# A change to a kernel

A Trainium2 kernel in Tile. Each change is traced through the code before it is run; then its result is given, and at the end why.

## The inputs

From the reference program:

~~~python
D_MODEL = 1024
BATCH = 1
SEQ = 512
DEPTH = 2
A_HEADS = 4
A_KDIM = 128
A_VDIM = 128
A_CHUNK = 64
B_GROUPS = 4
B_GDIM = 128
B_CHUNK = 128
C_QHEADS = 8
C_KVHEADS = 2
C_HDIM = 64
C_WINDOW = 128
C_BLOCK = 128
ROPE_THETA = 500000.0
ROPE_DIM = C_HDIM // 4
N_BRANCH = 3
D_FF = 4 * D_MODEL
EPS = 1e-6
A_KW = A_HEADS * A_KDIM
A_VW = A_HEADS * A_VDIM
B_W = B_GROUPS * B_GDIM
C_QW = C_QHEADS * C_HDIM
C_KVW = C_KVHEADS * C_HDIM
BRANCH_W = A_VW
SPLIT_SIZES = (A_KW, A_VW, A_KW, A_KW, A_VW, B_W, B_W, C_QW, C_KVW, C_KVW, N_BRANCH * D_MODEL)
D_IN = sum(SPLIT_SIZES)
kernel_name = 'hybrid_hgrn2_gmlp_swa_encoder'
_drawn_inputs = setup_inputs
def setup_inputs(seed: int = 0) -> dict:
    key = jax.random.key(seed)
    ks = jax.random.split(key, 14)
    f32 = jnp.float32
    def nrm(k, shape, scale):
        return jax.random.normal(k, shape, f32) * scale
    return {
        'x': nrm(ks[0], (BATCH, SEQ, D_MODEL), 1.0),
        'w_in': nrm(ks[1], (DEPTH, D_MODEL, D_IN), D_MODEL ** -0.5),
        'ln1': 1.0 + nrm(ks[2], (DEPTH, D_MODEL), 0.02),
        'lb_logits': nrm(ks[3], (DEPTH, 2, A_KW), 0.5),
        'a_norm': 1.0 + nrm(ks[4], (DEPTH, A_VDIM), 0.02),
        'w_s': nrm(ks[5], (DEPTH, B_GROUPS, B_CHUNK, B_CHUNK), B_CHUNK ** -0.5),
        'b_s': 1.0 + nrm(ks[6], (DEPTH, B_GROUPS, B_CHUNK), 0.1),
        'sink': nrm(ks[7], (DEPTH, C_QHEADS), 0.5),
        'w_br': nrm(ks[8], (DEPTH, N_BRANCH, BRANCH_W, D_MODEL), BRANCH_W ** -0.5),
        'w_out': nrm(ks[9], (DEPTH, D_MODEL, D_MODEL), D_MODEL ** -0.5),
        'ln2': 1.0 + nrm(ks[10], (DEPTH, D_MODEL), 0.02),
        'w_up': nrm(ks[11], (DEPTH, D_MODEL, D_FF), D_MODEL ** -0.5),
        'w_down': nrm(ks[12], (DEPTH, D_FF, D_MODEL), D_FF ** -0.5),
        'final_norm': 1.0 + nrm(ks[13], (D_MODEL,), 0.02),
    }
def setup_inputs(seed=0):
    import zlib
    import numpy as np
    out = dict(_drawn_inputs(seed))
    spreads = {}
    factors = {}
    for name, (base, spread) in spreads.items():
        noise = np.random.default_rng([zlib.crc32(name.encode()), seed]).standard_normal(out[name].shape)
        drawn = base * np.exp(spread * noise) if base else spread * noise
        out[name] = jnp.asarray(drawn.astype(out[name].dtype))
    for name, factor in factors.items():
        out[name] = (out[name] * factor).astype(out[name].dtype)
    return out
~~~

## The kernel

This version passes the check below. Parts that the changes do not touch are left out, as marked.

~~~python
import contextlib
import math
import numpy as np
import concourse.bass as bass
from concourse import mybir
F32 = mybir.dt.float32
F32R = mybir.dt.float32r
U8 = mybir.dt.uint8
AF = mybir.ActivationFunctionType
ALU = mybir.AluOpType
P = 128
S = 512
D = 1024
KT = D // P
# ... lines 15 to 17 left out
CW = 1024
# ... lines 19 to 22 left out
A_Q, A_I, A_FF, A_FB, A_G, B_U, B_V = [i * 512 for i in range(7)]
C_Q, C_K, C_V, G_Z = 3584, 4096, 4224, 4352
def ap_of(t, off, dims):
    return bass.AP(tensor=t.tensor, offset=t.offset + off, ap=[t.ap[0]] + dims)
def pairs(t, off=0):
    return ap_of(t, off, [[1, S // 2], [S // 2, 2]])
def by_two(pt):
    return pt.rearrange("p (a b) -> p a b", b=2)
def natural(t):
    return t.rearrange("p (a b) -> p a b", a=2)
def sorted_(pt):
    return ap_of(pt, 0, [[1, 2], [2, S // 2]])
def _chunk_keys():
    res = []
# ... lines 37 to 48 stand in the diff
        for qd in range(4):
            res += [(l, "up", qd, q, i) for q in range(4) for i in range(2)]
# ... lines 51 to 57 stand in the diff
    ctr = [0]
    pools = []
    def pool(**kw):
        p = tc.tile_pool(**kw)
        pools.append(p)
        return p.__enter__()
    cst = pool(name="cst", bufs=1)
    sb = pool(name="sb", bufs=1)
    pad = pool(name="pad", bufs=1)
    ps = pool(name="ps", bufs=4, space=bass.MemoryType.PSUM)
    dram = pool(name="dram", bufs=1, space=bass.MemoryType.DRAM)
    SLOTS = {"x": 16, "l": 8, "l2": 4, "tv": 8, "rb": 1, "jk": 1,
# ... lines 70 to 76 stand in the diff
    BANKS = {"m": 2, "a": 2, "c": 2, "s": 2}
    GROUPS = (("m", "m", "c", "c"), ("a", "a", "s", "s"))
    WR, WB, NZ, NCT, NSM = 3, 3, 3, 4, 3
    WQ = {"t3": 4, "b21": 2, "b22": 2}
    def nm(s):
        ctr[0] += 1
        return f"{s}_{ctr[0]}"
    def T(tag, name, dt=F32):
        where = part[HOME[tag]] if tag in HOME else sb
        return where.tile([P, S], dt, tag=tag, bufs=SLOTS[tag], name=nm(name))
# ... lines 87 to 106 left out
    def PT(tag, name):
        return ps.tile([P, S], F32, tag="p_" + tag, bufs=BANKS[tag], name=nm(name))
    boost = [False]
    def hp():
        return tc.high_priority() if boost[0] else contextlib.nullcontext()
    class later:
        def __init__(self, n):
            self.n = n
        def __enter__(self):
            tc.cur_priority += self.n
        def __exit__(self, *e):
            tc.cur_priority -= self.n
# ... lines 119 to 123 left out
    with hp():
# ... lines 125 to 128 left out
    wp = PT("s", "warm")
    for _ in range(10):
        nc.tensor.matmul(wp.rearrange("p (a b) -> p a b", a=4), warm, ap_of(warm, 0, [[0, 4], [1, P]]), start=True, stop=True)
# ... lines 132 to 148 left out
    def wload(*key):
        if key in ready:
            return ready.pop(key)
        with hp():
            raw = sb.tile([P, CW], F32, tag="wr", bufs=WR, name=nm("wr"))
            with tc.issue_after(last_u[0].ins) if key[:3] == (0, "f", 1) else contextlib.nullcontext():
                last_w[0] = nc.sync.dma_start(raw, ws[CHUNK[key]])
            return wsplit(raw, CHUNK[key] if key[1:] in SUMMED else None)
    def W(tag):
        return part["wt" if tag == "t3" else "wq"].tile([P, CW], F32, tag=tag, bufs=WQ[tag], name=nm(tag))
    class Unit:
        def __init__(self, *key, behind=None):
            self.key, self.t, self.behind = key, {}, behind
        def chunk(self, q, i):
            return ws[CHUNK[self.key + (q, i)]]
        def load(self, what):
            q = {"b11": 0, "t3": 1, "b22": 2, "b21": 3}[what]
            tag = what if what != "b11" else "t3" if self.key[1] == "un" else "wr"
            ts = self.t[what] = []
            for i in range(2):
                t = W(tag) if tag != "wr" else sb.tile([P, CW], F32, tag="wr", bufs=WR, name=nm("wr"))
                with hp(), tc.issue_after(self.behind[0].ins) if self.behind and what == "t3" else contextlib.nullcontext():
                    d = nc.sync.dma_start(t, self.chunk(q, i))
                    if self.key == (0, "un", 0):
                        last_u[0] = d
                ts.append(t)
            if what == "t3":
                self.add("t3", 2)
        def add(self, what, q):
            with hp():
                for i in range(2):
                    with tc.issue_after(self.behind[0].ins) if self.behind else contextlib.nullcontext():
                        nc.gpsimd.dma_start(self.t[what][i], self.chunk(q, i), accum_op=ALU.add)
    def whl():
        return (sb.tile([P, CW], F32R, tag="wh", bufs=WB, name=nm("wh")),
                sb.tile([P, CW], F32R, tag="wl", bufs=WB, name=nm("wl")))
    cast_i, sub_i, halves_i, third = [None], [None], [None], [None]
    def wsplit(raw, chunk=None):
        hi, lo = whl()
        cast_i[0] = nc.scalar.copy(hi, raw)
        if chunk is not None:
            nc.scalar.activation(lo, hi.bitcast(F32), AF.Copy, scale=-1.0)
            nc.gpsimd.dma_start(lo, ws[chunk].bitcast(F32R), accum_op=ALU.add)
            return hi, lo
        sub_i[0] = nc.vector.tensor_tensor(lo, raw, hi.bitcast(F32), ALU.subtract)
        return hi, lo
    def mm3(pt, whi, wlo, xhi, xlo, first, last):
        o, xh, xl = by_two(pt), pairs(xhi), pairs(xlo)
        nc.tensor.matmul(o, whi, xh, start=first, stop=False)
        nc.tensor.matmul(o, whi, xl, start=False, stop=False)
        return nc.tensor.matmul(o, wlo, xh, start=False, stop=last)
    def proj_part(xs, pt, w, ks):
        hi, lo = w
# ... lines 202 to 205 left out
    def proj(xs, name, *key, bank="m"):
        return proj_w(xs, name, wload(*key), bank=bank, late=key[1:] in SUMMED)
    def proj_w(xs, name, w, koff=0, bank="m", late=False):
        hi, lo = w
        pt = PT(bank, name)
        if late:
            o = by_two(pt)
            for k, x in enumerate(xs):
                for y in x:
                    nc.tensor.matmul(o, hi[:, k * P:(k + 1) * P], pairs(y), start=k == 0 and y is x[0], stop=False)
            for k, x in enumerate(xs):
                nc.tensor.matmul(o, lo[:, k * P:(k + 1) * P], pairs(x[0]), start=False, stop=k == len(xs) - 1)
            return pt
        for k, x in enumerate(xs):
            c = slice((koff + k) * P, (koff + k + 1) * P)
            mm3(pt, hi[:, c], lo[:, c], x[0], x[1], k == 0, k == len(xs) - 1)
        return pt
    def proj_four(xs, name, *key):
        pts = [PT(tag, name) for tag in ("m", "m", "a", "a")]
        for i in range(4):
            hi, lo = wload(*key, i)
# ... lines 227 to 232 left out
    def proj_tok(xs, name, key, group, mid=None):
        pts = [PT(tag, name) for tag in GROUPS[group]]
        nk = len(xs)
        for i in range(nk // 2):
            hi, lo = wload(*key, i)
            for k2 in range(2):
                k = 2 * i + k2
                h, l_ = pairs(hi, k2 * S), pairs(lo, k2 * S)
                turned = mid() if mid and k == nk // 2 - 1 else None
                for t in range(4):
                    tt = slice(t * P, (t + 1) * P)
                    xh, xl = xs[k][0][:, tt], xs[k][1][:, tt]
# ... lines 245 to 250 left out
    def split(src, hi, lo, scale=None):
        if scale is None:
            halves_i[0] = nc.scalar.copy(hi, src)
            return nc.vector.tensor_tensor(lo, src, hi.bitcast(F32), ALU.subtract)
        else:
            nc.scalar.activation(hi, src, AF.Copy, scale=scale)
            return nc.vector.scalar_tensor_tensor(lo, src, scale, hi.bitcast(F32), ALU.mult, ALU.subtract)
# ... lines 258 to 265 left out
        pt = PT("s", "bc")
# ... lines 267 to 271 left out
    def norm_feat(l, xf, xrows):
        n = Norm()
        n.xs, n.xf = [], xf
        n.xs.append(x0_first)
        for k in range(1, KT):
            hi, lo = T("x", "xh", F32R), T("x", "xl", F32R)
# ... lines 278 to 289 left out
    def norm_tok(which, l, xr, put=None, unit=1.0):
        n = Norm()
        n.xs, n.xf = [None] * KT, [None] * KT
# ... lines 293 to 296 left out
        def turn(fl, ts, banks="ssss"):
            w = len(ts) * P
            c0 = ts[0] * P
            for d in range(4 * fl, 4 * fl + 4):
# ... lines 301 to 313 left out
                parts = [x[:, c0:c0 + w] for x in n.xs[d]]
# ... lines 315 to 322 left out
        n.add, n.turn, n.end = add, turn, end
        return n
    def norm_rows(n):
        pt = bcast(n.rc)
        n.rb = T("rb", "rb")
        nc.scalar.copy(n.rb, pt)
    HT = 2 * P
# ... lines 330 to 345 left out
    def left_x(n):
        res = []
# ... lines 348 to 356 left out
    def block_products(unit, chain, product, on, nxt=None, order=(1, 7, 6, 2, 5, 4, 3), between=None, inner=None, ahead={}, apart=False, marks=(), apart_sums=False):
# ... lines 358 to 419 left out
    def by_token(hs):
        def product(n, pt, p, ks, hl, start):
            t = slice(p * P, (p + 1) * P)
            for k in ks:
                xh, xl = hs[k][n]
                c = (k % 2) * S
                o, h, l_ = by_two(pt), pairs(hl[0], c), pairs(hl[1], c)
                nc.tensor.matmul(o, xh[:, t], h, start=start and k == 0, stop=False, skip_group_check=True)
                nc.tensor.matmul(o, xl[:, t], h, start=False, stop=False, skip_group_check=True)
                i = nc.tensor.matmul(o, xh[:, t], l_, start=False, stop=k == 3, skip_group_check=True)
            return i
        return product
# ... lines 432 to 443 left out
    def up(unit, nxt, xo, between=None, ahead={}):
# ... lines 445 to 447 left out
        def product(n, pt, p, ks, hl, start):
            for k in ks:
                xh, xl = (ap_of(x, 0, [[1, P], [P, 2]]) for x in xo[k][n])
# ... lines 451 to 465 left out
        def half(which, p, src):
            hi, lo = first[p] if which == 1 else fresh()
# ... lines 468 to 545 left out
    waiting, at_copy = [], [None]
    def a_gates(l, h, z2, lbs):
# ... lines 548 to 567 left out
        else:
# ... lines 569 to 590 left out
            if h == 0:
                waiting.append(logs)
# ... lines 593 to 595 left out
    def a_head(l, h, ex, q, vt, oa):
        at = part["br"].tile([P, 4, P], F32, tag="at", bufs=2, name=nm("at"))
# ... lines 598 to 618 left out
        for li, L in enumerate(LEVELS):
            nb = 256 // L
            def turns(t, gap):
                def cols(c0, w):
# ... lines 623 to 627 left out
            if L < 32:
                kt_ = T("a", "kt")
                nc.scalar.copy(kt_.rearrange("p (b h i) -> p b h i", b=nb, h=2), ap_of(ex, 0, [[2 * L, nb], [2 * S + L, 2], [1, L]]))
# ... lines 631 to 645 left out
            for o_ap, i_, istep in ((ap_of(ex, X, [[Y + L - X, 2]] + d), PP + 1, R - PP - 1), (ap_of(qq, 0, [[S + L, 2]] + d), R + 1, PP - R - 1)):
                nc.vector.tensor_tensor(o_ap, o_ap, ap_of(ex, i_, [[istep, 2]] + z), ALU.mult)
            nc.vector.tensor_tensor(ap_of(ex, R, [[2 * S, 2], [1, nb]]), ap_of(ex, R, [[2 * S, 2], [2, nb]]), ap_of(ex, R + 1, [[2 * S, 2], [2, nb]]), ALU.mult)
# ... lines 649 to 651 left out
        for dr, (ko, qo) in enumerate(((0, P), (P, 0))):
            pt = PT("a", "kT")
# ... lines 654 to 657 left out
            ps_ = PT("a", "stp")
# ... lines 659 to 666 left out
            sts.append(st_)
            qds.append(qq[:, 1 - dr, qo:qo + W3])
            yield
        po = PT("a", "av")
        for tt in range(4):
            c = slice(tt * P, (tt + 1) * P)
            parts = [(at[:, tt], vt[tt][:, h * P:(h + 1) * P])]
            if tt > 0:
                parts.append((qds[0][:, (tt - 1) * P:tt * P], sts[0][:, tt - 1]))
            if tt < 3:
                parts.append((qds[1][:, c], sts[1][:, tt]))
            for i, (w_, m_) in enumerate(parts):
                nc.tensor.matmul(po[:, c], w_, m_, start=i == 0, stop=i == len(parts) - 1)
        sq = T("jk", "asq")
        ss = SM("ss", 4)
        for tt in range(4):
            c = slice(tt * P, (tt + 1) * P)
# ... lines 684 to 687 left out
        nc.vector.tensor_tensor(o.rearrange("p (a b) -> p a b", a=4), po.rearrange("p (a b) -> p a b", a=4), ap_of(rc, 0, [[1, 4], [0, P]]), ALU.mult)
        pt = PT("a", "oT")
        for tt in range(4):
            c = slice(tt * P, (tt + 1) * P)
            nc.tensor.transpose(pt[:, c], o[:, c], id_t)
        on = T("l", "on")
        nc.scalar.activation(on, pt, AF.Copy, scale=anorm_ap(l))
        oa.append(on)
        yield
    def steps(run, n):
        for _ in range(n):
            with hp():
                next(run)
    def overlap(run, tail, side, between):
        for i in range(len(LEVELS)):
            steps(run, 1)
            if i < 4:
                steps(tail, 1)
            if i:
                next(side, None)
# ... lines 708 to 713 left out
    def x_load(k):
        t = T("l", "x")
        with hp():
            nc.sync.dma_start(t, xT[:, k])
        x0.append(t)
    x0.append(x0v_t[:, 58:])
    x0_first = T("x", "xh", F32R), T("x", "xl", F32R)
    with hp():
        nc.scalar.activation(x0_first[0], x0[0], AF.Copy, scale=ln_ap("ln1", 0, 0))
    raw, hi, lo = sb.tile([P, CW], F32, tag="wr", bufs=WR, name=nm("wr")), *whl()
    for i in range(2):
        c = slice(i * S, (i + 1) * S)
        nc.sync.dma_start(raw[:, c], ws[CHUNK[(0, "bu", 0)], :, c])
        if i == 0:
            with hp():
                for j in range(2):
                    h = slice(j * HT, (j + 1) * HT)
                    nc.scalar.copy(hi[:, h], raw[:, h])
                nc.vector.scalar_tensor_tensor(x0_first[1], x0[0], ln_ap("ln1", 0, 0), x0_first[0].bitcast(F32), ALU.mult, ALU.subtract)
                nc.vector.tensor_tensor(lo[:, c], raw[:, c], hi[:, c].bitcast(F32), ALU.subtract)
        else:
            split(raw[:, c], hi[:, c], lo[:, c])
    ready[(0, "bu", 0)] = hi, lo
    x_load(1)
    ready[(0, "bu", 1)] = wload(0, "bu", 1)
    for k in range(2, KT):
        x_load(k)
    for key in ((0, "bu", 2), (0, "bu", 3), (0, "f", 0, 0), (0, "f", 0, 1), (0, "q", 0)):
        raw = W({"bu": "t3", "f": "b21", "q": "b22"}[key[1]])
        nc.sync.dma_start(raw, ws[CHUNK[key]])
        ready[key] = wsplit(raw)
    for i in range(8):
        t = T("tv", "xt")
        nc.sync.dma_start(t, xt[:, i // 2, (i % 2) * S:(i % 2 + 1) * S])
        x0r.append(t)
    id_t = const(ident, [P, P], name="id_t")
    n1 = norm_feat(0, x0, x0r)
# ... lines 751 to 758 stand in the diff
        def evac(pt, tag, name):
            t = T(tag, name)
            with hp():
                nc.vector.tensor_tensor(natural(t), sorted_(pt), natural(n1.rb), ALU.mult)
            return t
        def a_ffb(h):
            z2 = Z2("z2") if h else None
            parts = [z2[:, d] if h else T("zt", "z2") for d in range(2)]
            for d in range(2):
                pt = proj(xs, f'f{h}', l, 'f', h, d)
                with hp():
                    nc.vector.tensor_tensor(natural(parts[d]), sorted_(pt), natural(n1.rb), ALU.mult)
            return a_gates(l, h, z2 if h else parts, lbs)
        def gates_0():
            return a_ffb(0), evac(proj(xs, "q", l, "q", 0), "l", "q")
        def project_0():
            pts = [proj(xs, "f0", l, "f", 0, d, bank="c") for d in range(2)]
            norm_rows(n1)
            z2 = [evac(pt, "zt", "z2") for pt in pts]
            return z2, proj(xs, "q", l, "q", 0, bank="s")
        def evac_0(z2, pt):
            return z2, evac(pt, "l", "q")
        def gelu2(z, after=None):
            sq = T("jk", "gs")
            nc.scalar.activation(sq, z, AF.Square, scale=math.sqrt(GA))
            nc.vector.scalar_tensor_tensor(sq, sq, 1.0, z, ALU.add, ALU.mult)
            with tc.issue_after(after.ins) if after else contextlib.nullcontext():
                nc.scalar.activation(sq, sq, AF.Tanh, scale=GC)
            nc.vector.scalar_tensor_tensor(z, sq, 1.0, z, ALU.add, ALU.mult)
            return z
        def project_bu():
            if l:
                norm_rows(n1)
            pts = proj_four(xs, "bu", l, "bu")
            if l == 0:
                head_0.extend(project_0())
            return [evac(pt, "l2", "bu") for pt in pts]
# ... lines 796 to 798 left out
        hx = left_x(n1)
        if l == 0:
            head_0 = evac_0(*head_0)
        if l == 0:
            unit = Unit(l, "un", 0)
            for what in ("b11", "t3", "b21", "b22"):
                unit.load(what)
# ... lines 806 to 813 left out
        def on_tok(which, p, pt):
            A, V = nc.scalar, nc.vector
            lo_, hi_ = slice(p, p + 1), slice(2 + p, 3 + p)
            if which == "P12":
                vt[p] = T("tv", "vt")
                A.activation(vt[p], pt, AF.Copy, scale=rc[:, lo_])
            elif which == "P16":
                vt[2 + p] = T("tv", "vt")
                A.activation(vt[2 + p], pt, AF.Copy, scale=rc[:, hi_])
            elif which == "P7":
                bv[2 + p] = T("tv", "bv")
                A.activation(bv[2 + p], pt, AF.Copy, scale=sc[:, 10 + p:11 + p])
# ... lines 826 to 829 left out
            else:
                bv[p] = T("tv", "bv")
                A.activation(bv[p], pt, AF.Copy, scale=sc[:, 8 + p:9 + p])
        def on_gate(i):
            w = {}
            def keep(z, t, fl):
                nc.scalar.dma_start(thd[:, i * 4 + t, fl * S:(fl + 1) * S], z)
            def on(which, p, pt):
                A, V = nc.scalar, nc.vector
                if which in ("P16", "P7"):
                    w[which, p] = T("zt", "zt")
                    A.copy(w[which, p], pt)
                elif which in ("P12", "P1653"):
                    z, fl = T("zt", "zt"), int(which == "P1653")
                    A.activation(z, pt, AF.Tanh, scale=sc[:, 4 * fl + p:4 * fl + p + 1])
                    keep(z, p, fl)
                else:
                    z = w.pop(({"P165": "P7", "P74": "P16"}[which], p))
                    V.tensor_tensor(z, z, pt, ALU.add)
                    t, fl, c = {"P165": (2 + p, 1, 6 + p), "P74": (2 + p, 0, 2 + p)}[which]
                    A.activation(z, z, AF.Tanh, scale=sc[:, c:c + 1])
                    keep(z, t, fl)
            return on
        early = 1 if l else None
        def first_u():
# ... lines 855 to 864 stand in the diff
        end("G")
        end("wq")
        end("wt")
        begin("Y1")
        begin("br")
        if l == 0:
            amask_t = cst.tile([P, 5 * 32], U8, name="amask_t")
            am = T("a", "am")[:, 0:5 * 32]
            nc.sync.dma_start(am, amask)
# ... lines 874 to 884 left out
        run = a_head(l, 0, *head_0, vt, oa)
        steps(run, len(LEVELS))
        for i in range(4):
            gelu2(bu[i])
        for t in range(4):
            v = gelu2(bv[t], third[0] if l and t == 3 else None)
            st = SM("bn", 6)
            nc.vector.bn_stats(st, v)
            mv = SM("mv", 2)
            nc.vector.bn_aggr(mv, st)
            rs = SM("lr", 1)
            nc.vector.tensor_scalar(rs, mv[:, 1:2], 4 * EPS, None, ALU.add)
            nc.gpsimd.tensor_tensor(rs, rs, mhalf_t[:, 0:1], ALU.pow)
# ... lines 898 to 904 stand in the diff
            bb = ap_of(bsb_t, g * P, [[0, 4], [1, P]])
            nc.vector.tensor_tensor(y.rearrange("p (a b) -> p a b", a=4), pt.rearrange("p (a b) -> p a b", a=4), bb, ALU.add)
            nc.vector.scalar_tensor_tensor(bu[g], y, 0.5, bu[g], ALU.mult, ALU.mult)
            yb.append(bu[g])
        def y_split(ys, tag):
            res = []
            for y in ys:
                hi, lo = T(tag, "yh", F32R), T(tag, "yl", F32R)
                split(y, hi, lo)
# ... lines 914 to 934 stand in the diff
                nc.scalar.activation(th, z, AF.Tanh, scale=0.5)
            nc.vector.scalar_tensor_tensor(z, th, 1.0, z, ALU.add, ALU.mult)
        for t, view in ((cos_t, natural), (sin_t, sorted_)):
            nc.vector.tensor_tensor(view(t), view(t), natural(n1.rb), ALU.mult)
        def rot(pt, name):
            sh, z = T("g", "sh"), T("ch", name)
            with hp():
                nc.vector.stream_shuffle(sh, pt, list(range(8, 16)) + list(range(8)) + list(range(16, 32)))
                nc.vector.tensor_tensor(natural(z), sorted_(pt), natural(cos_t), ALU.mult)
            nc.vector.tensor_tensor(sh, sh, sin_t, ALU.mult)
            nc.vector.tensor_tensor(natural(z), natural(z), sorted_(sh), ALU.add)
            return z
        def project(h):
            return a_ffb(h), evac(proj(xs, "q", l, "q", h), "q", "q")
        def head(h, gq, between={}):
            nonlocal run
            nxt = a_head(l, h, *gq, vt, oa)
            overlap(nxt, run, banded, between)
            run = nxt
        head_1 = project(1)
        lo64, hi64 = slice(0, 64), slice(64, 128)
        ckp = proj(xs, "ck", l, "ck")
        ck = rot(ckp, "ck")
        cvT = evac(proj(xs, "cv", l, "cv"), "ch", "cv")
        k2 = [T("tv", "k2", F32R), T("tv", "k2", F32R)]
        klz = [T("tv", "kl", F32R), T("tv", "kl", F32R)]
        for g, r in enumerate((lo64, hi64)):
            nc.scalar.copy(k2[g][lo64], ck[r])
            nc.scalar.copy(k2[g][hi64], ck[r])
            nc.gpsimd.memset(klz[g][hi64 if g == 0 else lo64].bitcast(F32), 0.0)
            nc.vector.tensor_tensor(klz[g][r], ck[r], k2[g][r].bitcast(F32), ALU.subtract)
        cv = T("ch", "cvt")
        def turn_v():
            pt = PT("c", "vT")
            for n in range(4):
                nc.tensor.transpose(pt[:, n * P:(n + 1) * P], cvT[:, n * P:(n + 1) * P], id_t)
            nc.scalar.copy(cv, pt)
        def c_q(j):
            z = rot(proj(xs, "cq", l, "cq", j), "cq")
            qs = [T("ch", "q2", F32R), T("ch", "q2", F32R)]
            for h, (r, o) in enumerate(((lo64, hi64), (hi64, lo64))):
                with tc.issue_after(at_copy[0].ins) if j == 0 else contextlib.nullcontext():
# ... lines 977 to 980 left out
        def c_scores(j, n, qs):
# ... lines 982 to 984 left out
            mx, sums, es = SM("mx", 2), SM("su", 2), SM("es", 2)
            Ps = []
            for h in range(2):
                hd = j * 2 + h
                t = slice(n * P, (n + 1) * P)
                pt = PT("c", "sc")
                o = by_two(pt[:, :nk])
                for i, kk in enumerate((k2[h], klz[h])):
                    nc.tensor.matmul(o, qs[h][:, t], ap_of(kk, lo_ * P, [[1, nk // 2], [nk // 2, 2]]), start=i == 0, stop=i == 1)
                s = CT("sc")
                nc.vector.tensor_tensor_reduce(natural(s[:, :nk]), ap_of(pt, 0, [[1, 2], [2, nk // 2]]), natural(cmask_t[:, mo:mo + nk]), -0.125, snk_t[:, l * 8 + hd:l * 8 + hd + 1], ALU.add, ALU.min, mx[:, h:h + 1])
                Ps.append(s)
            for h in range(2):
                nc.scalar.activation(Ps[h][:, :nk], Ps[h][:, :nk], AF.Exp, scale=-1.0, bias=mx[:, h:h + 1], accum_out=sums[:, h:h + 1])
            nc.vector.tensor_tensor(es, mx, snk_t[:, l * 8 + 2 * j:l * 8 + 2 * j + 2], ALU.subtract)
# ... lines 1000 to 1002 left out
            for h in range(2):
                if h == 0:
                    nc.vector.tensor_scalar(Ps[h][:, :nk], Ps[h][:, :nk], es[:, h:h + 1], None, ALU.mult)
                else:
                    nc.scalar.activation(Ps[h][:, :nk], Ps[h][:, :nk], AF.Copy, scale=es[:, h:h + 1])
            return j, n, lo_, hi_ - lo_, Ps
        def c_out(j, n, lo_, nb, Ps):
            if n == 0:
                yc.append(T("l", "yc"))
            pT = part["br"].tile([P, 3, 2, P], F32, tag="pT", bufs=1, name=nm("pT"))
            for h in range(2):
                pt = PT("s", "pT")
                for b in range(nb):
                    c = slice(b * P, (b + 1) * P)
                    nc.tensor.transpose(pt[:, c], Ps[h][:, c], id_t)
                nc.scalar.copy(pT[:, :nb, h], pt[:, :nb * P].rearrange("p (a b) -> p a b", a=nb))
            po = PT("s", "po")
            TOGETHER.append(([], False))
            for b in range(nb):
                kb = (lo_ + b) * P
                for h, r in enumerate((lo64, hi64)):
                    i = nc.tensor.matmul(po[r, 0:P], cv[:, kb + h * 64:kb + (h + 1) * 64], pT[:, b, h], start=b == 0, stop=b == nb - 1, tile_position=(0, h * 64), skip_group_check=True)
                    TOGETHER[-1][0].append(i.ins.name)
            nc.scalar.copy(yc[j][:, n * P:(n + 1) * P], po[:, 0:P])
        def gates(tag, i, fl):
            res = []
            for t in range(4):
                z = T(tag, "th")
                nc.gpsimd.dma_start(z, thd[:, i * 4 + t, fl * S:(fl + 1) * S])
                res.append(z)
            return res
# ... lines 1034 to 1040 stand in the diff
                for n in range(4):
                    cur = c_scores(j, n, qs)
                    if (j, n) == (0, 0):
                        turn_v()
                    if n == 1 and j < 3:
                        nxt = c_q(j + 1)
                    if prev is not None:
                        c_out(*prev)
                    prev = cur
                    yield
# ... lines 1051 to 1073 stand in the diff
                        kept.append(T("l", "mC"))
                    m = th[t] if fl else kept[t]
                    with hp():
                        i = nc.vector.scalar_tensor_tensor(m, th[t], 1.0, pts[t], ALU.add, ALU.mult)
                    if fl == 0:
# ... lines 1079 to 1084 stand in the diff
            with tc.issue_after(first_c.ins):
                nc.vector.scalar_tensor_tensor(oa[h], oa[h], 0.5, sg[h], ALU.mult, ALU.mult)
                split(oa[h], hi, lo)
            ys.append((hi, lo))
        end("br")
        begin("Y2")
        mcs = []
        def turn_sum(fl):
            for d in range(4 * fl, 4 * fl + 4):
                pt = PT("s" if fl else "c", "mT")
                for t in range(4):
                    tp = nc.tensor.transpose(pt[:, t * P:(t + 1) * P], mcs[fl][t][:, (d % 4) * P:(d % 4 + 1) * P], id_t)
# ... lines 1097 to 1116 stand in the diff
                    with tc.issue_after(summed[0].ins) if fl and t > 1 else contextlib.nullcontext():
                        nc.vector.scalar_tensor_tensor(th[t], th[t], 1.0, pts[t], ALU.add, ALU.mult)
                    nc.vector.tensor_tensor(mc[t], mc[t], th[t], ALU.add)
            mcs.append(mc)
            if fl == 0:
                turn_sum(0)
        xr = [[T("l", "xr"), T("l", "xr")] for _ in range(4)]
        def residual():
            for fl in range(2):
                for t in range(4):
                    with tc.issue_after(last_w[0].ins):
                        nc.gpsimd.dma_start(xr[t][fl], xsrc[:, t, fl * S:(fl + 1) * S])
        xf, xo, xb, xa = [None] * KT, [{} for _ in range(4)], [None] * 4, [None] * 4
        Z4("xf")
        def put_x(d, src, g):
            V = nc.vector
            t = xf[d] = Z() if d < 4 else T("h", "xf")
            nc.scalar.activation(t, src, AF.Copy, scale=g)
            if d < 4:
                p1 = T("l2", "x1", F32R).rearrange("p (a b) -> p a b", a=2)
                split(t[:, 0:HT], p1[:, 0], p1[:, 1])
                xo[d][1] = p1[:, 0], p1[:, 1]
                b_ = xb[d] = T("tv", "xb", F32R), T("tv", "xb", F32R)
                sd = T("rb", "sd")[:, 0:HT]
                V.tensor_tensor(sd, t[:, 0:HT], t[:, HT:], ALU.subtract)
                xo[d][7] = two(b_, 0)
                split(sd, *xo[d][7])
            else:
                d -= 4
                sa = xa[d] = T("h", "sa")
                V.tensor_tensor(sa[:, 0:HT], t[:, HT:], xf[d][:, HT:], ALU.subtract)
                V.scalar_tensor_tensor(sa[:, HT:], sa[:, 0:HT], -1.0, xf[d][:, 0:HT], ALU.mult, ALU.subtract)
                a_ = T("x", "xh", F32R), T("x", "xl", F32R)
                split(sa, *a_)
                xo[d][5], xo[d][6] = two(a_, 0), two(a_, 1)
        def rest_of_x():
            for d in range(4):
                v_ = T("x", "xh", F32R), T("x", "xl", F32R)
                split(xf[d + 4], *v_)
                xo[d][2], xo[d][4] = two(v_, 0), two(v_, 1)
        def last_of_x():
            with tc.issue_after(sub_i[0].ins):
                for d in range(4):
                    sd = T("h", "sd")[:, 0:HT]
                    nc.vector.scalar_tensor_tensor(sd, xf[d + 4][:, 0:HT], -1.0, xa[d][:, HT:], ALU.mult, ALU.subtract)
                    xo[d][3] = two(xb[d], 1)
                    split(sd, *xo[d][3])
        n2 = norm_tok("ln2", l, xr, put_x)
        for fl in range(2):
            pts = proj_tok(ms, "wo", (l, "wo", fl), fl, None if fl else lambda: (residual(), turn_sum(1))[1])
            for t in range(4):
                with hp():
                    nc.vector.scalar_tensor_tensor(xr[t][fl], pts[t], 0.5, xr[t][fl], ALU.mult, ALU.add)
                    n2.add(t, fl)
            if fl == 0:
                with hp():
# ... lines 1173 to 1178 left out
        unit = Unit(l, "up", 0, behind=last_m)
        for what in ("b11", "t3", "b21", "b22"):
            unit.load(what)
        def rest_of_norm(mm):
            with hp():
                with tc.issue_after(mm.ins):
# ... lines 1185 to 1189 left out
        n1 = norm_tok("ln1", l + 1, xr, None, 1.0 / math.sqrt(D) if last else 1.0)
        fn_t, held = [], []
        def finish(ts):
            n = len(ts)
            ss = SM("s4", 4)[:, 0:n]
            nc.vector.scalar_tensor_tensor(ss, ap_of(n1.ss, 2 * ts[0], [[2, n]]), EPS, ap_of(n1.ss, 2 * ts[0] + 1, [[2, n]]), ALU.add, ALU.add)
# ... lines 1196 to 1198 left out
        def scaled(ts, rc):
            for i, t in enumerate(ts):
                nc.scalar.activation(xr[t][0], xr[t][0], AF.Copy, scale=rc[:, i:i + 1])
# ... lines 1202 to 1205 left out
        def done(t, fl):
# ... lines 1207 to 1209 left out
            if last:
                if fl == 0:
                    nc.vector.tensor_tensor(xr[t][0], xr[t][0], fn_t[0], ALU.mult)
                if (t, fl) == (0, 1):
                    held.append(finish((0,)))
                elif (t, fl) == (1, 1):
                    with tc.issue_after(sq.ins):
# ... lines 1217 to 1228 left out
        for qd in range(4):
            nxt = Unit(l, "dn", qd)
            hs, ahead, marks = up(unit, nxt, xo) if qd else up(unit, nxt, xo, factors, {4: rest_of_x, 5: last_of_x})
            if l == 0 and qd == 1:
                with tc.issue_after(marks[0][0].ins):
                    lbs = lower_bounds()
            unit, nxt = nxt, Unit(l, "up", qd + 1) if qd < 3 else None if last else Unit(l + 1, "un", 0)
            if qd == 3:
                if last:
                    for fl in range(2):
                        fn_t.append(Z())
# ... lines 1240 to 1243 left out
            down(qd, unit, nxt, hs, ahead, xr, r2, nr2, done, last, marks)
            unit = nxt
        if not last:
            with hp():
# ... lines 1248 to 1253 left out
def _chunks(w_in, w_br, w_out, w_up, w_down):
    def tproj(w, cols):
        return w[:, cols].reshape(KT, P, P).transpose(1, 0, 2).reshape(P, CW)
    def halves(w, r, cols):
        return rows(w, r, cols.reshape(S // 2, 2).T.reshape(S))
    def rows(w, r, cols):
        return w[r:r + 2 * P, cols].reshape(2, P, S).transpose(1, 0, 2).reshape(P, CW)
    def col(base, i):
        return np.arange(base + i * P, base + (i + 1) * P)
    qcols = [np.concatenate([np.arange(C_Q + j * 64, C_Q + j * 64 + 64), np.arange(C_Q + (4 + j) * 64, C_Q + (4 + j) * 64 + 64)]) for j in range(4)]
    crows = np.concatenate([q - C_Q for q in qcols])
    quads = ((0, 0), (0, 1), (1, 1), (1, 0))
    def make(l, kind, *a):
        wi = w_in[l]
        if kind == "bu":
            return rows(wi, a[0] * 2 * P, np.arange(B_U, B_U + S))
# ... lines 1270 to 1276 stand in the diff
        if kind == "q":
            return tproj(wi, col(A_Q, a[0]))
        if kind == "ck":
            return tproj(wi, col(C_K, 0))
        if kind == "cv":
            return tproj(wi, col(C_V, 0))
        if kind == "cq":
# ... lines 1284 to 1293 stand in the diff
            return halves(w[crows] if br == 2 else w, i * 2 * P, np.arange(fl * S, (fl + 1) * S))
        if kind == "wo":
            return halves(w_out[l], a[1] * 2 * P, np.arange(a[0] * S, (a[0] + 1) * S))
        if kind == "up":
            qd, q, i = a
            kh, fh = quads[q]
            return rows(w_up[l], kh * S + i * 2 * P, np.arange(qd * D + fh * S, qd * D + (fh + 1) * S))
        qd, q, i = a
        kh, fh = quads[q]
        return halves(w_down[l], qd * D + kh * S + i * 2 * P, np.arange(fh * S, (fh + 1) * S))
    return np.stack([make(*k) for k in _chunk_keys()])
def _host(x, w_in, ln1, lb_logits, a_norm, w_s, b_s, sink, w_br, w_out, ln2, w_up, w_down, final_norm):
    a = {}
    xT = np.ascontiguousarray(x[0].T.reshape(KT, P, S).transpose(1, 0, 2))
    a["xT"] = xT
    a["xt"] = np.ascontiguousarray(x[0].reshape(4, P, D).transpose(1, 0, 2))
    a["ws"] = _chunks(w_in, w_br, w_out, w_up, w_down)
    a["fnb"] = final_norm.reshape(1, D)
    a["x0v"] = np.concatenate([
        ln1.reshape(16, P).T, ln2.reshape(16, P).T, final_norm.reshape(8, P).T, a_norm.reshape(2, P).T,
        lb_logits.reshape(16, P).T, xT[:, 0]], axis=1)
    a["bsb"] = np.ascontiguousarray(b_s.reshape(1, 1024))
    a["snk"] = np.ascontiguousarray(sink.reshape(2, 2, 4).transpose(0, 2, 1).reshape(1, 16))
    a["wst"] = np.ascontiguousarray(w_s.transpose(0, 3, 1, 2)).reshape(DEPTH, P, S)
    f = np.float32
    inv = np.power(f(500000.0), -np.arange(8, dtype=f) * f(2.0 / 16)).astype(f)
    ang = (np.arange(S, dtype=f)[:, None] * inv[None, :]).astype(f)
    cos, sin = np.cos(ang).astype(f).T, np.sin(ang).astype(f).T
    rope = np.zeros((P, 2, S), f)
# ... lines 1323 to 1328 left out
    rope[:, 1] = rope[:, 1].reshape(P, 2, S // 2).transpose(0, 2, 1).reshape(P, S)
    a["rope"] = rope
    i, j = np.arange(P)[:, None], np.arange(P)[None, :]
    cm = np.zeros((P, 3 * P), f)
    cm[:, :P] = np.where(j >= i, 0.0, NEG)
    cm[:, 2 * P:] = np.where(j <= i, 0.0, NEG)
    a["cmask"] = cm
    am = [i == j]
    for L in LEVELS[1:5]:
        am.append((i // (2 * L) == j // (2 * L)) & (i // L != j // L))
    a["amask"] = np.concatenate([np.concatenate([m[r:r + 32, r:r + 32] for r in range(0, P, 32)]) for m in am], axis=1).astype(f)
    a["ident"] = np.eye(P, dtype=f)
    return a
_NAMES = ["x0v", "xT", "xt", "ws", "fnb", "bsb", "snk", "wst", "rope", "cmask", "amask", "ident"]
def _together(order):
    at = {n: float(k) for k, n in enumerate(order)}
    for names, first in TOGETHER:
        k = (min if first else max)(at[n] for n in names)
        for j, n in enumerate(names):
            at[n] = k + (j + 1) / 64 if first else k - (len(names) - j) / 64
    return sorted(order, key=at.get)
def kernel(**inputs):
# ... lines 1351 to 1353 left out
    host = _host(**{k: np.asarray(v) for k, v in inputs.items()})
    arrays = {f"in_{name}_dram": np.ascontiguousarray(host[name]) for name in _NAMES}
    def build(order):
        nc = _bacc.Bacc("TRN2", target_bir_lowering=False, num_devices=1, dynamic_dma_scratch_size=4096)
        args = [nc.dram_tensor(n, v.shape, mybir.dt.from_np(v.dtype), kind="ExternalInput").ap() for n, v in arrays.items()]
        args.append(nc.dram_tensor("out_0_dram", (P, 4, D), F32, kind="ExternalOutput").ap())
# ... lines 1360 to 1371 left out
    o = np.asarray(r.results[0]["out_0_dram"])
    return np.ascontiguousarray(o.transpose(1, 0, 2).reshape(S, D))[None]
~~~

## The check

Each version is built for the chip and then run in the instruction-level simulator with its race detector on. The run must end, and the outputs must be finite and agree with the reference within bounds. A version can fail by a data race, a semaphore race, a deadlock, NaN or inf, wrong values, a read of memory that it has not written, or a refusal by the build. The simulator fills memory that was never written with NaN and refuses most reads of bytes that still belong to an earlier tile. Tile gives a tile its slot at its first write; tiles of one tag take their slots in the order in which the code first writes them, while other ready work may be reordered; a deadlock over slots is found when the kernel is built. The race detector takes semaphore waits and drains, with what follows from them, as order. Queue order serves between TensorE's matmuls and transposes, except in the row-tile case below; on another engine it does not order a compute instruction's write after an earlier compute instruction's read, whatever the distance. It also counts as data races, when nothing orders them, two engines on one PSUM bank and 32-partition quadrant, reads included; two matmuls from different row tiles of one tiling mode into one bank and quadrant; and two Pool instructions in which different Q7 cores both read or both write the same 16 partitions, the cores being counted from each operand's start partition. A wait on an engine's compute instruction covers its earlier compute instructions. Most reads of SBUF or PSUM bytes last written under another tensor's name are refused, padding included.

## Change 1, to the kernel above

~~~diff
--- before.py
+++ after.py
@@ -37,12 +37,11 @@
     for l in range(DEPTH):
         res += [(l, "bu", i) for i in range(4)]
         res += [(l, "f", 0, 0), (l, "f", 0, 1), (l, "q", 0)]
-        res += [(l, "un", u, q, i) for u in range(3) for q in range(4) for i in range(2)]
+        res += [(l, "un", u, q, i) for u in range(4) for q in range(4) for i in range(2)]
         for h in range(1, NH):
             res += [(l, "f", h, 0), (l, "f", h, 1), (l, "q", h)]
         res += [(l, "ck"), (l, "cv")] + [(l, "cq", j) for j in range(4)]
-        for d in range(KT):
-            res += [(l, "gz", d)] + [(l, "yb", d // 2)] * (d % 2 == 0)
+        res += [(l, "yb", a) for a in range(4)]
         res += [(l, "ag", h) for h in range(NH)]
         res += [(l, "y", br, fl, i) for br in (2, 0) for fl in range(2) for i in range(2)]
         res += [(l, "wo", fl, i) for fl in range(2) for i in range(4)]
@@ -51,7 +50,7 @@
             res += [(l, "dn", qd, q, i) for q in range(4) for i in range(2)]
     return res
 CHUNK = {k: i for i, k in enumerate(_chunk_keys())}
-SUMMED = [("f", 1, 1), ("q", 1), ("ck",), ("cv",), ("cq", 0), ("cq", 1), ("gz", 0), ("gz", 1), ("cq", 2), ("f", 2, 0), ("f", 2, 1), ("q", 2), ("cq", 3)]
+SUMMED = [("f", 1, 1), ("q", 1), ("ck",), ("cv",), ("cq", 0), ("cq", 1), ("cq", 2), ("f", 2, 0), ("f", 2, 1), ("q", 2), ("cq", 3)]
 TOGETHER = []
 def trunk(tc, x0v, xT, xt, ws, fnb, bsb, snk, wst, rope, cmask, amask, ident, out):
     nc = tc.nc
@@ -70,7 +69,7 @@
              "xs": 16, "zt": 6,
              "yh": 8,
              "q": 2, "a": 3, "ao": 1, "g": 2, "ch": 7,
-             "yi": 16, "th": 8, "mg": 4,
+             "yi": 16, "th": 4, "mg": 4,
              "h": 26, "u": 4}
     HOME = {t: p for p, ts in {"G": ("xs", "zt"), "Y1": ("yh",), "br": ("q", "a", "ao", "g", "ch"), "Y2": ("yi", "th", "mg"), "mlp": ("h", "u")}.items() for t in ts}
     part = {}
@@ -751,8 +750,8 @@
     lbs = None
     xsrc = xt
     xspill = dram.tile([P, 4, D], F32, name="xspill")
-    thd = dram.tile([P, 8, D], F32, name="thd")
-    mgd = dram.tile([P, KT, S], F32, name="mgd")
+    thd = dram.tile([P, 12, D], F32, name="thd")
+    mbd = dram.tile([P, 4, D], F32, name="mbd")
     mcd = dram.tile([P, 4, S], F32, name="mcd")
     for l in range(DEPTH):
         xs = n1.xs
@@ -855,10 +854,10 @@
             bu.extend(project_bu())
             if early == 0:
                 head_0.extend(gates_0())
-        for u in range(3):
-            nxt = Unit(l, "un", u + 1) if u < 2 else None
+        for u in range(4):
+            nxt = Unit(l, "un", u + 1) if u < 3 else None
             inner = (first_u if u == 0 and l else None) if u != early else lambda: head_0.extend(gates_0())
-            block_products(unit, "csc"[u], by_token(hx), on_gate(u - 1) if u else on_tok, nxt, inner=inner)
+            block_products(unit, "cscs"[u], by_token(hx), on_gate(u - 1) if u else on_tok, nxt, inner=inner)
             unit = nxt
             if l == 0 and u == 1:
                 head_0 = a_gates(l, 0, head_0[0], lbs), head_0[1]
@@ -898,7 +897,7 @@
             nc.vector.tensor_scalar(v, v, mv[:, 0:1], rs[:, 0:1], ALU.subtract, ALU.mult)
         yb = []
         for g in range(4):
-            pt = PT("s", "mx")
+            pt = PT("c", "mx")
             for n in range(4):
                 nc.tensor.matmul(pt[:, n * P:(n + 1) * P], bv[n][:, g * P:(g + 1) * P], wst_t[:, g * P:(g + 1) * P], start=True, stop=True)
             y = T("g", "yb")
@@ -914,21 +913,26 @@
                 res.append((hi, lo))
             return res
         ys = y_split(yb, "yh")
-        wbr = [None]
-        def merge_b(d):
-            z = evac(proj(xs, "gz", l, "gz", d), "l2", "gz")
-            with hp():
-                nc.scalar.activation(z, z, AF.Tanh, scale=0.5)
-            if d % 2 == 0:
-                wbr[0] = wload(l, "yb", d // 2)
-            yp = proj_w(ys, "yB", wbr[0], (d % 2) * 4)
-            m = T("g", "mg")
-            with hp():
-                nc.vector.scalar_tensor_tensor(natural(m), natural(z), 1.0, sorted_(yp), ALU.add, ALU.mult)
-            nc.gpsimd.dma_start(mgd[:, d], m)
+        def merge_b(a):
+            hi, lo = wload(l, "yb", a)
+            for p in range(2):
+                th = T("l2", "thB")
+                parts = mbd[:, 2 * p:2 * p + 2, a * HT:(a + 1) * HT]
+                nc.gpsimd.dma_start(th.rearrange("p (a b) -> p a b", a=2), thd[:, 2 * p:2 * p + 2, a * HT:(a + 1) * HT])
+                pt = PT("m", "yB")
+                for j in range(2):
+                    t, o = slice((2 * p + j) * P, (2 * p + j + 1) * P), by_two(pt[:, j * HT:(j + 1) * HT])
+                    for k, (xh, xl) in enumerate(ys):
+                        h, l_ = (ap_of(w, k * HT, [[1, P], [P, 2]]) for w in (hi, lo))
+                        nc.tensor.matmul(o, xh[:, t], h, start=k == 0, stop=False)
+                        nc.tensor.matmul(o, xl[:, t], h, start=False, stop=False)
+                        nc.tensor.matmul(o, xh[:, t], l_, start=False, stop=k == 3)
+                with hp():
+                    nc.vector.scalar_tensor_tensor(th, th, 1.0, pt, ALU.add, ALU.mult)
+                nc.gpsimd.dma_start(parts, th.rearrange("p (a b) -> p a b", a=2))
         sg = []
         def gate_a():
-            sg.append(evac(proj(xs, "ag", l, "ag", len(sg)), "l2", "ag"))
+            sg.append(evac(proj(xs, "ag", l, "ag", len(sg)), "l", "ag"))
         def silu(z, after):
             th = T("jk", "th")
             with tc.issue_after(after.ins):
@@ -1034,7 +1038,7 @@
         def fill(*ds):
             with later(30000):
                 for d in ds:
-                    merge_b(d)
+                    gate_a() if d is None else merge_b(d)
         def c_run():
             prev, qs = None, c_q(0)
             for j in range(4):
@@ -1051,23 +1055,21 @@
                 qs = nxt
             c_out(*prev)
         banded = c_run()
-        head(1, head_1, {2: lambda: fill(0), 5: lambda: fill(1)})
+        head(1, head_1, {2: lambda: fill(None, None), 5: lambda: fill(0)})
         head(2, project(2))
-        fill(2, 3)
+        fill(None, 1)
         head(3, project(3))
-        steps(run, 4)
+        steps(run, 3)
         for _ in banded:
             pass
-        fill(4, 5, 6, 7)
+        fill(2, None, 3)
         with later(30000):
-            for h in range(4):
-                gate_a()
             ys = y_split(yc, "yh")
             for z in sg:
                 silu(z, halves_i[0])
             kept = []
             for fl in range(2):
-                th = gates("ch", 0, fl)
+                th = gates("ch", 1, fl)
                 pts = proj_tok(ys, "yC", (l, "y", 2, fl), 0)
                 for t in range(4):
                     if fl == 0:
@@ -1079,6 +1081,11 @@
                         first_c = i
                     if fl:
                         nc.gpsimd.dma_start(mcd[:, t], m)
+                    else:
+                        nc.gpsimd.dma_start(m, mbd[:, t, 0:S], accum_op=ALU.add)
+                if fl == 0:
+                    with later(-30000), hp(), tc.issue_after(first_c.ins):
+                        next(run)
         ys = []
         for h in range(4):
             hi, lo = T("tv", "yh", F32R), T("tv", "yl", F32R)
@@ -1097,20 +1104,18 @@
                 if d % 4 == 1:
                     pair = tp
                 hi, lo = T("yi", "mgh", F32R), T("yi", "mgl", F32R)
-                m = T("th", "mB")
-                last_m[0] = nc.gpsimd.dma_start(m, mgd[:, d])
                 with hp():
-                    summed[0] = nc.vector.tensor_tensor(m, m, pt, ALU.add)
-                    split(m, hi, lo)
+                    summed[0] = split(pt, hi, lo)
                 ms[d] = (hi, lo)
             return pair
         ms, summed, last_m = [None] * KT, [None], [None]
         for fl in range(2):
-            th = gates("th" if fl else "l2", 1, fl)
+            th = gates("th" if fl else "l2", 2, fl)
             mc = kept if fl == 0 else [T("mg", "mC") for _ in range(4)]
             if fl:
                 for t in range(4):
                     nc.gpsimd.dma_start(mc[t], mcd[:, t])
+                    last_m[0] = nc.gpsimd.dma_start(mc[t], mbd[:, t, S:], accum_op=ALU.add)
             pts = proj_tok(ys, "yA", (l, "y", 0, fl), fl)
             for t in range(4):
                 with hp():
@@ -1270,7 +1275,7 @@
         if kind == "un":
             u, q, i = a
             kh, fh = quads[q]
-            base = (A_I, B_V)[fh] if u == 0 else G_Z + (2, 0)[u - 1] * D + fh * S
+            base = (A_I, B_V)[fh] if u == 0 else G_Z + (1, 2, 0)[u - 1] * D + fh * S
             return halves(wi, kh * S + i * 2 * P, np.arange(base, base + S))
         if kind == "f":
             return tproj(wi, col((A_FF, A_FB)[a[1]], a[0]))
@@ -1284,10 +1289,9 @@
             return tproj(wi, qcols[a[0]])
         if kind == "ag":
             return tproj(wi, col(A_G, a[0]))
-        if kind == "gz":
-            return tproj(wi, col(G_Z + D, a[0]))
         if kind == "yb":
-            return w_br[l][1][:, a[0] * 2 * P:(a[0] + 1) * 2 * P].reshape(4, P, 2, P).transpose(1, 2, 0, 3).reshape(P, CW)
+            cols = a[0] * 2 * P + np.arange(2 * P).reshape(P, 2).T.reshape(2 * P)
+            return w_br[l][1][:, cols].reshape(4, P, 2 * P).transpose(1, 0, 2).reshape(P, CW)
         if kind == "y":
             br, fl, i = a
             w = w_br[l][br]
~~~

### Trace

1. The diff in order.
 - Chunk keys: "un" goes from 3 to 4 units, "gz" is gone, "yb" stays at four chunks under new keys.
 - SUMMED loses its two "gz" keys.
 - SLOTS: "th" goes from 8 to 4; "l" (8) and "l2" (4) stay.
 - DRAM: `thd` becomes [P,12,D], `mgd` is replaced by `mbd` [P,4,D].
 - Unit loop: four units, chains "cscs".
 - `mx` moves from bank tag "s" to "c".
 - `merge_b` becomes token-major and writes `mbd`; `gate_a` evacuates into tag "l" instead of "l2".
 - `fill` accepts None for `gate_a`; the calls are reordered; `steps(run, 4)` becomes 3, the last step coming after fl 0 of the C branch.
 - Gate indices become 1 for C and 2 for A; `kept` and `mc` gain accumulating DMAs from `mbd`.
 - `turn_sum` splits straight from PSUM.
 - Host: "un" bases, the "yb" layout, no "gz".

2. Gate indices and `thd`. `on_gate(u - 1)` with u = 1, 2, 3 gives i = 0, 1, 2, so rows 0 to 11, and the tensor has 12. Bases `G_Z + (1, 2, 0)[u - 1] * D` make i = 0 the B gate, 1 the C gate and 2 the A gate. `merge_b` reads rows 2p and 2p+1 (i = 0), C reads `gates("ch", 1, fl)`, A reads `gates(..., 2, fl)`. All agree.

3. Are the columns of `merge_b` consistent? For a = 0..3 the weight holds 256 columns in even-then-odd order. The read `[[1, P], [P, 2]]` at k*HT yields positions 0, 128, 1, 129, which are columns 0, 1, 2, 3. The output is therefore natural, at `pt[:, j*HT:(j+1)*HT]`. `hi` is 4*256 = 1024 wide, equal to CW. The two j groups use disjoint column halves of one bank. The j = 1 start clears the bits of j = 0 only after j = 0 has stopped, and the Trainium skill's PSUM page says that clearing leaves the data. Both groups are complete, so the sums stand.

4. Does `mbd` get its bytes before they are read? `merge_b(a)` stores columns a*256..a*256+255 of tokens 2p and 2p+1. C with fl 0 reads `mbd[:, t, 0:S]`, that is a = 0 and 1; A with fl 1 reads `mbd[:, t, S:]`, a = 2 and 3. The calls `fill(0)`, `fill(None, 1)` and `fill(2, None, 3)` precede both in the code, and `mbd` is a Tile tile, so Tile tracks the dependence. The accumulating DMAs are issued from gpsimd, which the skill's DMA page requires, and their destinations `m` and `mc[t]` are already written.

5. `turn_sum` now has `split(pt, hi, lo)`: a ScalarE copy from PSUM, then a VectorE subtract with one PSUM input and one SBUF input. The skill allows one tensor input from PSUM. `last_m[0]` is assigned in the fl 1 loop before `Unit(l, "up", 0, behind=last_m)`. No fault here.

6. Tag "l" next, because `gate_a` moved into it. `where.tile([P, S], dt, tag=tag, bufs=SLOTS[tag])` gives eight slots. Among the users in the middle of a layer are `q` of head 0 (released with that head), `on` (four, kept in `oa`), `yc` (four), `kept` as `T("l", "mC")` (four), and now `sg` (four). Before the change the peaks were on 4 + yc 4 = 8, then on 4 + kept 4 = 8: exactly full.

7. First writes after the change. `fill(None, None)` in head 1 gives sg0 and sg1. The tail of head 0 gives on0 and that of head 1 gives on1. The banded run writes yc0 to yc3. `fill(None, 1)` gives sg2. The tail of head 2 gives on2. `fill(2, None, 3)` gives sg3. Up to sg3 that is 4 + 3 + 4 = 11 tiles for 8 slots. `steps(run, 3)` leaves the last step, with on3, for later.

8. Does it stop already at the `yc` tiles? A `yc` tile is released once `y_split(yc, "yh")` has read it, and its "yh" slots come free when all the `merge_b` matmuls are done. `merge_b(3)` needs "m" banks and weights, not sg3, and other ready work may be reordered. So a scheduler could split yc0, yc1 and yc2 early and hand their slots to on2, yc3 and sg3. This point alone does not prove a stop.

9. After all `yc` are split, the live tiles in "l" are sg0..sg3 and on0..on2, seven of eight. The fl 0 loop of C then wants four new ones through `kept.append(T("l", "mC"))`, written by `i = nc.vector.scalar_tensor_tensor(m, th[t], 1.0, pts[t], ALU.add, ALU.mult)`. The first trip, kept0, takes the eighth slot. The second trip, kept1, needs a release.

10. Who releases a slot? `silu` works in place on `sg` and frees nothing. The last readers of `sg[h]` and `oa[h]` are `nc.vector.scalar_tensor_tensor(oa[h], oa[h], 0.5, sg[h], ...)` and `split(oa[h], hi, lo)`. The kept tiles are read by the A branch, which needs `ys` made from `oa`. So only that multiply can free anything.

11. Could the multiply for h = 0 run after kept0 and free two slots? It stands under `with tc.issue_after(first_c.ins)`. The assignment `first_c = i` is under `if fl == 0:` inside `for t in range(4)`, with no test on t: trip 0 sets it to kept0's write and trip 3 leaves it at kept3's write. `if fl:` excludes fl 1. The multiply runs on the same engine, VectorE, so the edge applies: every multiply is issued after kept3 is written.

12. The cycle: kept1 waits for a slot; slots come only from sg or oa; their multiply waits for kept3; kept3 comes after kept1 within the tag. The need is 4 + 3 + 4 = 11 against 8. Releasing every yc early does not help, since none is counted. Deferring on3 saves one slot where three more would be needed. on3's own write is also after the kept writes in the code and cannot break the cycle.

13. Can the left-out lines enlarge "l"? HOME does not list it, and every printed allocation takes `SLOTS["l"]`, printed as 8; the SLOTS entries are otherwise all printed.

14. Weighing. The data paths of steps 2 to 5 agree, and no race or wrong index was found there. The slot cycle of step 12 does not depend on the schedule and is met in layer 0, while the kernel is being built, before any simulated value exists. The forecast is a deadlock over the slots of tag "l".

Verdict before the run: it deadlocks (chance of passing: 5 in 100).

### Result

The version deadlocked.

~~~text
DeadlockException: Deadlock detected!
Tile mC_835_4443 (needed by I-4444, InstTensorScalarPtr from kernel.py::1079) is waiting for a slot of tag 'l' of pool 'sb' (bufs=8); all of that tag's slots are held by ag_469_2503, ag_474_2536, ag_671_3551, ag_800_4274, mC_834_4440, on_479_2568, on_609_3257, on_745_3969.
Tile yC_847_4471 (needed by I-4485, InstMatmult from kernel.py::246) is waiting for a slot of tag 'p_c' of pool 'ps' (bufs=2); all of that tag's slots are held by yC_826_4378, yC_827_4379.
Tile wh_876_4609 (needed by I-4611, InstTensorCopy from kernel.py::187) is waiting for a slot of tag 'wh' of pool 'sb' (bufs=3); all of that tag's slots are held by wh_850_4475, wh_853_4505, wh_873_4579.
Tile wr_922_4787 (needed by I-4788, InstDMACopy from kernel.py::154) is waiting for a slot of tag 'wr' of pool 'sb' (bufs=3); all of that tag's slots are held by wr_875_4607, wr_902_4705, wr_905_4735.
If the tiles on a line above must be live at the same time, raise bufs= for their tag or give some of them another tag.
  line 1374, in kernel: nc = build(_together(products_of(build(None))))
  line 1365, in build: with _tile.TileContext(nc, schedule_with_timeline_sim=True) as tc:
~~~

## Trying a fix

Step 12 found this fault. In tag 'l', bufs=8, the message's holders are its sg (ag_469, ag_474, ag_671, ag_800), its on0 to on2 (on_479, on_609, on_745) and kept0 (mC_834); mC_835 at line 1079 is kept1. The gates need another tag.

~~~diff
--- before.py
+++ after.py
@@ -917,5 +917,5 @@
             hi, lo = wload(l, "yb", a)
             for p in range(2):
-                th = T("l2", "thB")
+                th = T("g", "thB")
                 parts = mbd[:, 2 * p:2 * p + 2, a * HT:(a + 1) * HT]
                 nc.gpsimd.dma_start(th.rearrange("p (a b) -> p a b", a=2), thd[:, 2 * p:2 * p + 2, a * HT:(a + 1) * HT])
@@ -933,5 +933,5 @@
         sg = []
         def gate_a():
-            sg.append(evac(proj(xs, "ag", l, "ag", len(sg)), "l", "ag"))
+            sg.append(evac(proj(xs, "ag", l, "ag", len(sg)), "l2", "ag"))
         def silu(z, after):
             th = T("jk", "th")
~~~

Tag "l" now holds three on tiles and four kept, and on3 makes eight. The four gates fill "l2", so thB moves to "g", where one short-lived tile at a time takes the place of the old "mg". No tag grows. The A branch's "l2" loads wait for the gate multiplies, as before. The risks are a race that the deadlock hid and the left-out lines of a_head, whose last step now runs later. Chance of passing: 80 in 100.

The patched version passed the check.

The run confirms that both moves together clear the deadlock and pass the check; the patched version was not run on a chip. Neither move was tested alone. The patch cures the fault by giving the gates other slots, and it keeps every `fill` call and the deferred last step of head 3. In return `thB` now shares the two slots of "g" with `sh` and the `y` tiles.

## Why change 1 failed

A tile keeps its slot until its last access, read or write, has run, and first writes within a tag follow the code's order. So a tag needs a slot for the tile of a first write, and one for every earlier tile of the tag whose last access is held behind that write. The rule comes from the code and the message; the passing run agrees. Before the change the gates were in "l2", first written after the last merge, and "l" peaked at exactly eight.

The build stops while ordering instructions, so there is no program and nothing reaches a chip.

The trace in hindsight. The forecast was right, by the right cause. Steps 9 to 12 decided it.

Two side remarks are false. Step 1 says "yb" stays "at four chunks under new keys"; the keys are unchanged, `(l, "yb", 0)` to `(l, "yb", 3)`, before from `d // 2` on even `d`, now from `a`. Their places in the list and their contents change. Step 11 says that `if fl:` excludes fl 1; the guard that does so is `if fl == 0:`, while `if fl:` runs for fl 1 alone. The conclusion about `first_c` stands.

The result settles step 8's doubt: no `yc` tile is among the holders, so the build got past that point. The trace named no second fault, and the patched version met none in the check.

To carry over. When a change moves long-lived tiles to another tag, count all tiles of that tag live together, and follow each holder's last access through the data it needs and through any `issue_after` edge, for which the value that the loop leaves in the variable counts, to see whether it waits for a later tile of the same tag.
